# A change to a kernel

A Trainium2 kernel in raw Bass. Each change is traced through the code before it is run; then its result is given, and at the end why.

## The inputs

From the reference program:

~~~python
D_MODEL = 1024
BATCH = 1
SEQ = 512
DEPTH = 1
DEC_BATCH = 8
DEC_SEQ = 1
PAST_LEN = 2048
PAGE_SIZE = 128
MIX_WIDTH = D_MODEL
HEAD_DIM = 64
ATTN_WIDTH = MIX_WIDTH // 2
N_Q_HEADS = ATTN_WIDTH // HEAD_DIM
N_KV_HEADS = 2
GQA_GROUP = N_Q_HEADS // N_KV_HEADS
KV_WIDTH = N_KV_HEADS * HEAD_DIM
WINDOW = 128
GM_WIDTH = MIX_WIDTH - ATTN_WIDTH
GM_GROUPS = 4
GM_DIM = GM_WIDTH // GM_GROUPS
CHUNK = 128
D_FF = 2816
PLE_DIM = 256
IN_COLS = ATTN_WIDTH + 2 * KV_WIDTH + 2 * GM_WIDTH
SPLITS = (ATTN_WIDTH, ATTN_WIDTH + KV_WIDTH, ATTN_WIDTH + 2 * KV_WIDTH,
          ATTN_WIDTH + 2 * KV_WIDTH + GM_WIDTH)
RMS_EPS = 1e-6
LN_EPS = 1e-5
ATTN_SCALE = HEAD_DIM ** -0.5
kernel_name = "hymba_swa_sink_gmlp_macaron_step"
_drawn_inputs = setup_inputs
def setup_inputs(seed: int = 0) -> dict:
    key = jax.random.key(seed)
    ks = iter(jax.random.split(key, 40))
    f32 = jnp.float32
    L, D, F = DEPTH, D_MODEL, D_FF
    def nrm(shape, scale):
        return jax.random.normal(next(ks), shape, f32) * scale
    def gain(shape):
        return 1.0 + nrm(shape, 0.05)
    return {
        "x_prompt": nrm((BATCH, SEQ, D), 1.0),
        "x_sample": nrm((DEC_BATCH, DEC_SEQ, D), 1.0),
        "cache_k_win": nrm((L, DEC_BATCH, WINDOW, N_KV_HEADS, HEAD_DIM), 1.0),
        "cache_v_win": nrm((L, DEC_BATCH, WINDOW, N_KV_HEADS, HEAD_DIM), 1.0),
        "p_prompt": nrm((L, BATCH, SEQ, PLE_DIM), 1.0),
        "p_sample": nrm((L, DEC_BATCH, DEC_SEQ, PLE_DIM), 1.0),
        "g_ffn1": gain((L, D)),
        "w1_ffn1": nrm((L, D, F), D ** -0.5),
        "w3_ffn1": nrm((L, D, F), D ** -0.5),
        "w2_ffn1": nrm((L, F, D), F ** -0.5),
        "g_mix": gain((L, D)),
        "w_in": nrm((L, D, IN_COLS), D ** -0.5),
        "b_in": nrm((L, IN_COLS), 0.02),
        "attn_sinks": nrm((L, N_Q_HEADS), 0.5),
        "gm_ln_g": gain((L, GM_WIDTH)),
        "gm_ln_b": nrm((L, GM_WIDTH), 0.02),
        "gm_w_s": nrm((L, GM_GROUPS, CHUNK, CHUNK), CHUNK ** -0.5),
        "gm_b_s": 1.0 + nrm((L, GM_GROUPS, CHUNK), 0.1),
        "w_out": nrm((L, MIX_WIDTH, D), MIX_WIDTH ** -0.5),
        "b_out": nrm((L, D), 0.02),
        "g_ffn2": gain((L, D)),
        "w1_ffn2": nrm((L, D, F), D ** -0.5),
        "w3_ffn2": nrm((L, D, F), D ** -0.5),
        "w2_ffn2": nrm((L, F, D), F ** -0.5),
        "g_ple": gain((L, D)),
        "w_ple_gate": nrm((L, D, D), D ** -0.5),
        "w_ple_proj": nrm((L, PLE_DIM, D), PLE_DIM ** -0.5),
        "g_final": gain((D,)),
    }
def setup_inputs(seed=0):
    import zlib
    import numpy as np
    out = dict(_drawn_inputs(seed))
    spreads = {}
    factors = {'attn_sinks': 8.0, 'gm_ln_b': 2.855, 'b_out': 3.337, 'g_ffn2': 3.458, 'g_ple': 169.957}
    for name, (base, spread) in spreads.items():
        noise = np.random.default_rng([zlib.crc32(name.encode()), seed]).standard_normal(out[name].shape)
        drawn = base * np.exp(spread * noise) if base else spread * noise
        out[name] = __import__('jax').numpy.asarray(drawn.astype(out[name].dtype))
    for name, factor in factors.items():
        out[name] = (out[name] * factor).astype(out[name].dtype)
    return out
~~~

## The kernel

This version passes the check below. Parts that the changes do not touch are left out, as marked.

~~~python
import collections
from contextlib import ExitStack
import concourse.bass as bass
from concourse import mybir
F32 = mybir.dt.float32
F32R = mybir.dt.float32r
I32 = mybir.dt.int32
ALU = mybir.AluOpType
ACT = mybir.ActivationFunctionType
AX_X = mybir.AxisListType.X
P = 128
D, FF, PLE = 1024, 2816, 256
TP, TS = 512, 8
T = TP + TS
HALF = T // 2
NB = TP // P
KD, KF, KP = D // P, FF // P, PLE // P
HD, NQ, NKV, GQ = 64, 8, 2, 4
GM, GG = 512, 4
# ... lines 20 to 29 left out
Y_BANKS = (1, 0, (4, 2), (7, 5), 3)
ROW_BANK = 6
TOKEN_BANK = (5, 3)
N_WHOLE = KD - 3
N_TOKEN = 2
CUT = N_TOKEN * P
ROW0, ROW = N_WHOLE * P, (KD - N_WHOLE) * P
# ... lines 37 to 41 left out
N_IN = 14
# ... lines 43 to 59 left out
H_SLOT = (2, 3, 0, 1, 2, 3, 0, 1, 2, 3, 0)
# ... lines 61 to 71 left out
N_STD = 8
# ... lines 73 to 80 left out
def ffn_steps():
    loads = ffn_loads()
    steps = []
# ... lines 84 to 100 left out
    def put(n, place, *what):
        at[(n, place)] = at.get((n, place), []) + list(what)
# ... lines 103 to 110 left out
    for n, (kind, p, i) in enumerate(UNITS):
# ... lines 112 to 124 left out
        kind, p, i = UNITS[n]
# ... lines 126 to 186 left out
def last_keys(s):
    if s == 0:
        return [("in", u) for u in range(N_IN)]
    return [("gate", 0), ("proj", 0), ("proj", 1)] + [("gate", m) for m in range(1, KD)]
def weight_plan(steps):
# ... lines 192 to 204 left out
        for key in (last_keys(0) + [("out", m) for m in range(KD)] if s == 0 else last_keys(1)):
# ... lines 206 to 209 left out
    def tile(key, s_, parts=1):
# ... lines 211 to 217 left out
    for s in range(2):
        half = 1
        for kind, *arg in ffn_loads():
# ... lines 221 to 233 left out
            elif kind == "last":
# ... lines 235 to 243 left out
                tile(last_keys(s)[0], (MIX_SLOTS, LAST_SLOTS)[s][0])
            else:
                for r, t in enumerate(arg[0]):
                    key = ("up", s, t)
# ... lines 248 to 250 left out
        if s == 0:
            keys = last_keys(0) + [("out", m) for m in range(KD)]
# ... lines 253 to 255 left out
        else:
            for n, key in enumerate(last_keys(1)[1:], 1):
                tile(key, LAST_SLOTS[n])
    return done, cell, slot, free, raw, index
def mixer_steps():
    extra = {
        (1, 3): [("stat_sum",)],
        (1, 4): [("cache_turn",)],
# ... lines 264 to 272 stand in the diff
        (9, 7): [("s_copy",)],
        (10, 2): [("s_turn",)],
        (10, 3): [("s_max",)],
# ... lines 276 to 278 left out
        (11, 4): [("s_pt",), ("norm_stats", 3), ("norm_sums",)],
# ... lines 280 to 282 left out
        (12, 4): [("spatial", 0), ("gm", 0)],
        (12, 6): [("gm_lo", 0)],
        (12, 7): [("spatial", 1)],
        (13, 0): [("gm", 1)],
        (13, 2): [("gm_lo", 1)],
        (13, 4): [("spatial", 2)],
        (13, 6): [("gm", 2)],
    }
    def put(u, k, *stages):
        extra[(u, k)] = list(stages) + extra.get((u, k), [])
    for u, name in enumerate(IN_ORDER[:-1]):
        if name[0] == "g":
# ... lines 295 to 301 stand in the diff
        put(u + 1, 1, ("p_scale", i))
        put(u + 1, 3, ("p_turn", i, 0))
        put(u + 1, 5, ("p_turn", i, 1))
        put(u + 1, 7, ("values", i))
        put(u + 2, 2, ("o_take", i))
    steps = []
    for u in range(14):
        for k in range(KD):
            steps += extra.pop((u, k), [])
            steps.append(("gemm", u, k))
# ... lines 312 to 318 stand in the diff
    steps = mixer_steps()
    ffn = ffn_steps()
    done, cell, slot, free, raw, index = weight_plan(ffn)
    with ExitStack() as ctx:
# ... lines 323 to 342 left out
        ones = sb("ones", [P, P])
# ... lines 344 to 354 left out
                w_raw = sb("w_raw", [P, 14, 512], scope=under)
            wl = sb("w_lo", [P, 14, 512], F32R, s)
# ... lines 357 to 377 left out
        with ExitStack() as s:
# ... lines 379 to 389 left out
            mix_hi = sb("mix_hi", [P, 8, T], F32R, s)
# ... lines 391 to 394 left out
            ws_t = sb("ws_t", [P, GG, P], scope=s)
            bs_all = sb("bs_all", [P, GG, P], scope=s)
# ... lines 397 to 402 left out
            with ExitStack() as early:
                ws_rows = sb("ws_rows", [P, GG, P], scope=early)
            sp = sb("sp", [P, T], scope=s)
            sps = (sp, diag)
            s_p = sb("s_p", [64, W + 1], scope=s)
# ... lines 408 to 413 stand in the diff
            st = sb("st", [P, 32], scope=s)
            bn = sb("bn", [P, NB + 1, GG, 6], scope=s)
            mv = sb("mv", [P, NB + 1, 2], scope=s)
            w00 = sb("w00", [TS, GG], scope=s)
            w00_diag = sb("w00_diag", [TS, GG, TS], scope=s)
# ... lines 419 to 425 left out
            s_sp = sb("s_sp", [P, GG, TS], scope=s)
# ... lines 427 to 442 left out
        ps = ctx.enter_context(nc.psum_tensor("ps", [P, 8, 512], F32))
        raw_in = [sem(f"raw_in{i}") for i in range(10)]
        w_hi_ready, w_lo_ready = sem("w_hi_ready"), sem("w_lo_ready")
# ... lines 446 to 454 left out
        x_ready = sem("x_ready")
# ... lines 456 to 470 left out
        w_negated, last_lo, out_lo = sem("w_negated"), sem("last_lo"), sem("out_lo")
        next_lo = sem("next_lo")
# ... lines 473 to 482 left out
        ws_turned, ws_taken, ws_ready = sem("ws_turned"), sem("ws_taken"), sem("ws_ready")
        g_turned, g_taken = sem("g_turned"), sem("g_taken")
        kv_turned, kv_taken = sem("kv_turned"), sem("kv_taken")
        ws_summed, bs_ready = sem("ws_summed"), sem("bs_ready")
# ... lines 487 to 495 left out
        gm_ready, gm_hi, gm_lo = sem("gm_ready"), sem("gm_hi"), sem("gm_lo")
# ... lines 497 to 509 left out
        xf_ready = sem("xf_ready")
        y_turned = sem("y_turned")
        y_ready, y_right_ready = [sem(f"y_ready{b}") for b in range(NB + 1)], sem("y_right_ready")
        out_done = sem("out_done")
# ... lines 514 to 538 left out
        def w_part(s, n, k_half, m):
            kind, p, i = UNITS[n]
            if kind == "up":
# ... lines 542 to 550 left out
        def slot_read(s, p):
            before = [q for q in range(p) if H_SLOT[q] == H_SLOT[p]]
            if not before:
                return done[("up", s, N_STD - 1)]
# ... lines 555 to 559 left out
        def flat(ap):
            return ap.rearrange("p a t -> p (a t)")
        def banks(first, step):
# ... lines 563 to 574 stand in the diff
                                                  and key not in next_first)}
        def lo_wait(eng, key):
            if key in by_pool:
# ... lines 578 to 580 left out
            elif key in first_out:
                eng.wait_ge(out_lo, first_out.index(key) + 1)
            elif key in next_first:
                eng.wait_ge(next_lo, next_first.index(key) + 1)
            elif key in first_up:
                eng.wait_ge(up_lo, first_up.index(key) + 1)
            elif key in late_gates:
                eng.wait_ge(gate_lo, late_gates.index(key) + 1)
            else:
                i = summed.index(key)
                eng.wait_ge(lo_in[i % 2], 16 * (i // 2 + 1))
        def std_source(key):
            if key[0] == "up":
# ... lines 594 to 605 left out
        def std_key(s, arg):
            kind, *rest = arg
            if kind == "next":
                return last_keys(s)[rest[0]]
            return (kind, s, *rest)
# ... lines 611 to 619 left out
        def _(sp_):
# ... lines 621 to 683 left out
            for r0, name in ((C_LNG, "gm_ln_g"), (C_LNB, "gm_ln_b")):
                sp_.dma_start(rows[r0:r0 + GG, :], a[name][0].rearrange("(k p) -> k p", p=P)).then_inc(rows_in, 16)
            load_ffn(0, 2)
            def store_windows():
                sp_.wait_ge(kv_taken, 4)
                sp_.dma_start(o["v_win_prompt"][0, 0].rearrange("w h d -> w (h d)"), v_rows[:, NB - 1, :]
                              ).then_inc(out_done, 16)
                sp_.dma_start(o["k_win_prompt"][0, 0].rearrange("w h d -> w (h d)"), k_rows[:, 0, :]
                              ).then_inc(out_done, 16)
                sp_.dma_start(o["v_win_sample"][0, :, W - 1].rearrange("b h d -> b (h d)"), v_rows[0:TS, NB, :]
                              ).then_inc(out_done, 16)
                sp_.dma_start(o["k_win_sample"][0, :, W - 1].rearrange("b h d -> b (h d)"), k_rows[0:TS, 1, :]
                              ).then_inc(out_done, 16)
            def load_mixer():
# ... lines 698 to 713 left out
                for dst, src in ((o["k_win_sample"], a["cache_k_win"]), (o["v_win_sample"], a["cache_v_win"])):
                    sp_.dma_start(dst[0, :, 0:W - 1].rearrange("b w h d -> b (w h d)"),
                                  src[0, :, 1:W].rearrange("b w h d -> b (w h d)")).then_inc(out_done, 16)
# ... lines 717 to 745 left out
            sp_.wait_ge(out_done, 16 * 8)
# ... lines 747 to 750 left out
            for key in last_keys(1)[1:]:
                if key == ("gate", 4):
# ... lines 753 to 762 stand in the diff
            sp_.wait_ge(y_ready[NB], 1)
            sp_.dma_start(o["y_sample"].rearrange("b t (k c) -> k (b t) c", k=KD), y_s[:]).then_inc(out_done, 16)
            sp_.wait_ge(out_done, 16 * 14)
        @block.scalar
        def _(act):
            def split_hi(key):
                act.wait_ge(raw_in[slot[key]], raw[key])
                nc.scalar.activation(w_at(wh, key), w_at(w_raw, key), ACT.Copy).then_inc(w_hi_ready, 1)
                if key in summed:
                    act.wait_ge(w_hi_ready, index[key] + 1)
                    nc.scalar.activation(w_at(wl, key), w_at(wh, key).bitcast(F32), ACT.Copy,
                                         scale=-1.0).then_inc(w_negated, 1)
            def x_hi(stat, m):
                act.wait_ge(x_ready, 8 * stat + m - 7)
                nc.scalar.activation(xg[stat][0][:, m, :], x[:, m, :], ACT.Copy,
                                     scale=col(8 * stat + m)).then_inc(xg_hi_ready, 1)
            def square(stat, m, bufs):
                act.wait_ge(x_ready, 8 * stat + m - 7)
                act.wait_ge(sq_added, max(9 * stat + m - 7 - len(bufs), 9 * stat - 8))
                nc.scalar.activation(bufs[m % len(bufs)][:], x[:, m, :], ACT.Square).then_inc(sq_made, 1)
            def spread(stat):
                act.wait_ge(stat_spread, stat + 1)
                nc.scalar.activation(rstd[:, 0:TP], ps[:, 6, :], ACT.Copy).then_inc(rstd_ready, 1)
                nc.scalar.activation(rstd[:, TP:T], ps[:, 7, 8:8 + TS], ACT.Copy).then_inc(rstd_ready, 1)
            def ffn_stage(s):
                for kind, *arg in ffn:
# ... lines 789 to 801 left out
                    elif kind == "xo_hi":
# ... lines 803 to 808 left out
                        nc.scalar.activation(xo_at(xo_hi, op), xo_at(xo_raw, op),
                                             ACT.Copy).then_inc(xo_hi_ready, 1)
                    elif kind == "w_hi_a":
# ... lines 812 to 814 left out
                        nc.scalar.activation(w_cells(wh, s, j, "a11"), w_cells(w_raw, s, j, "a11"),
                                             ACT.Copy).then_inc(unit_hi, 1)
                    elif kind == "w_hi_13":
                        j, = arg
                        act.wait_ge(w_summed, 4 * (N_UNIT * s + j) + 2)
                        nc.scalar.activation(w_cells(wh, s, j, "s1", 2), w_cells(w_raw, s, j, "s1", 2),
                                             ACT.Copy).then_inc(unit_hi, 1)
                    elif kind == "w_hi_24":
                        j, = arg
                        act.wait_ge(w_summed, 4 * (N_UNIT * s + j) + 4)
                        nc.scalar.activation(w_cells(wh, s, j, "s2", 2), w_cells(w_raw, s, j, "s2", 2),
                                             ACT.Copy).then_inc(unit_hi, 1)
# ... lines 827 to 837 left out
                    elif kind == "w_hi_22":
# ... lines 839 to 843 left out
                        nc.scalar.activation(w_cells(wh, s, j, "a22"), w_second(s, j, 1), ACT.Copy).then_inc(unit_hi, 1)
# ... lines 845 to 871 left out
                    elif kind == "h_hi":
# ... lines 873 to 876 left out
                        nc.scalar.activation(flat(hop_hi[:, H_SLOT[p], 0:n, :]), flat(hop[:, H_SLOT[p], 0:n, :]),
                                             ACT.Copy).then_inc(h_hi_ready, 1)
                    elif kind == "hs_hi":
# ... lines 880 to 882 left out
                        nc.scalar.activation(flat(hop_hi[:, H_SLOT[p], 3:7, :]), flat(hop[:, H_SLOT[p], 3:7, :]),
                                             ACT.Copy).then_inc(hs_hi_ready, 1)
                    elif kind == "x_hi":
                        x_hi(2 * s + 1, *arg)
                    elif kind == "sq":
                        m, = arg
                        stat = 2 * s + 1
                        act.wait_ge(x_ready, 8 * stat + m - 7)
# ... lines 891 to 899 left out
                    elif kind == "p_split" and s:
                        act.wait_ge(p_ready, KP)
                        nc.scalar.activation(p_hi[:], p_t[:], ACT.Copy).then_inc(pple_hi, 1)
# ... lines 903 to 935 left out
            split_hi(("up", 0, 2))
# ... lines 937 to 940 left out
            for kind, *arg in steps:
                if kind == "gemm" and arg[1] == (2 if arg[0] < 6 else 5) and 2 < arg[0] < 13:
                    split_hi(mix_keys[arg[0] + 2])
                elif kind == "gemm" and arg == [12, 7]:
                    split_hi(("out", 1))
                elif kind == "gemm" and arg == [13, 5]:
# ... lines 947 to 949 left out
                elif kind == "cache_turn":
                    act.wait_ge(cache_turned, 1)
                    nc.scalar.activation(cache_k_t[:], ps[:, 4:6, :].rearrange("p a (b w) -> p (a b) w", w=W),
                                         ACT.Copy).then_inc(cache_taken, 1)
                elif kind == "ws_turn":
# ... lines 955 to 960 stand in the diff
                    c = {"q": C_Q, "k": C_K, "v": C_V, "u": C_U, "g": C_G}[name[0]] + j
                    act.wait_ge(z_scaled, u + 1)
                    if name[0] in "ug":
# ... lines 964 to 972 left out
                elif kind == "gelu_mid":
                    act.wait_ge(gelu_arg, n_gelu)
                    nc.scalar.activation(tb, tb, ACT.Tanh, scale=GELU_C).then_inc(gelu_tanh, 1)
                elif kind == "g_turn":
                    g, bank = arg[0], 4
                    act.wait_ge(g_turned, g + 1)
                    nc.scalar.activation(g_rows[:, 0:NB, g * P:(g + 1) * P],
                                         ps[:, bank, :].rearrange("p (b c) -> p b c", c=P), ACT.Copy)
                    nc.scalar.activation(g_rows[0:TS, NB, g * P:(g + 1) * P], ps[0:TS, bank + 1, 0:P],
                                         ACT.Copy).then_inc(g_taken, 1)
                elif kind == "scores" and arg[0] == 0:
                    nc.scalar.activation(s_st[:, 6:7], ones[0:64, 0:1], ACT.Exp)
                elif kind == "kv_turn":
                    act.wait_ge(kv_turned, 1)
                    nc.scalar.activation(v_rows[:, 0:NB, :], ps[:, 6, :].rearrange("p (b c) -> p b c", c=P),
                                         ACT.Copy).then_inc(kv_taken, 1)
                    nc.scalar.activation(v_rows[0:TS, NB, :], ps[0:TS, 7, 0:P], ACT.Copy).then_inc(kv_taken, 1)
                    nc.scalar.activation(k_rows[:, 0, :], ps[:, 7, P:2 * P], ACT.Copy).then_inc(kv_taken, 1)
                    nc.scalar.activation(k_rows[0:TS, 1, :], ps[0:TS, 7, 2 * P:3 * P], ACT.Copy).then_inc(kv_taken, 1)
# ... lines 992 to 1000 left out
                elif kind == "p_turn":
# ... lines 1002 to 1004 left out
                    nc.scalar.activation(probs_t[:, b, :, 0:kn, :],
                                         ps[:, 6, :].rearrange("p (c k q) -> p c k q", c=NKV, k=2)[:, :, 0:kn, :],
                                         ACT.Copy).then_inc(probs_taken, 1)
                elif kind == "o_take":
# ... lines 1009 to 1011 left out
                    nc.scalar.activation(mix_hi[:, i // 2, part], ps[:, 7, part], ACT.Copy).then_inc(o_hi, 1)
                elif kind == "spatial" and arg[0] >= 2:
                    b = arg[0] - 2
                    act.wait_ge(g_normed, b + 1)
                    if b == 0:
                        act.dma_start(o["gm_v_prompt"][0, 0], gv_rows[:, b, :]).then_inc(out_done, 16)
                    else:
                        act.dma_start(o["gm_v_sample"][0].rearrange("b t c -> (b t) c"), gv_rows[0:TS, b, :]
                                      ).then_inc(out_done, 16)
                elif kind == "gm":
                    g = arg[0]
                    act.wait_ge(gm_ready, g + 1)
                    nc.scalar.activation(mix_hi[:, 4 + g, :], sps[g % 2][:], ACT.Copy, scale=0.5).then_inc(gm_hi, 1)
# ... lines 1025 to 1029 left out
                elif kind == "s_take":
                    act.wait_ge(s_out, 1)
                    for c in range(NKV):
                        part = slice(c * HD, (c + 1) * HD)
                        nc.scalar.activation(mix_hi[part, 0:4, TP:T],
                                             s_o[part, :, c * GQ:(c + 1) * GQ].rearrange("p s j -> p j s"),
                                             ACT.Copy).then_inc(s_hi, 1)
# ... lines 1037 to 1042 left out
            act.wait_ge(out_done, 16 * 8)
# ... lines 1044 to 1046 left out
            for m in range(N_WHOLE):
# ... lines 1048 to 1054 left out
                act.wait_ge(x_ready, 24 + m + 1)
                nc.scalar.activation(sq[:], x[:, m, :], ACT.Square).then_inc(sq_made, 1)
            t = slice(CUT, T)
            for m in range(N_WHOLE, KD):
# ... lines 1059 to 1062 left out
                act.wait_ge(x_ready, 24 + m + 1)
                nc.scalar.activation(sq[:, t], x[:, m, t], ACT.Square).then_inc(sq_made, 1)
            def token_gate(b):
                act.wait_ge(last_made, KD - N_WHOLE + b + 1)
# ... lines 1067 to 1070 left out
            act.wait_ge(x_ready, 24 + KD + 1)
            nc.scalar.activation(ta[:, 0:ROW], x_t[:, 0, :], ACT.Square, accum_out=token_sums[:, 0:1]).then_inc(sq_made, 1)
            token_gate(1)
            def y_rows(b):
                nc.scalar.activation(y[:, b, 0:512], ps[:, Y_BANKS[b], :], ACT.Copy, scale=rs[:, b:b + 1]
                                     ).then_inc(y_ready[b], 1)
            act.wait_ge(rs_ready, 1)
            act.wait_ge(y_turned, 1)
            y_rows(0)
            for b in range(N_TOKEN, NB):
                for h in range(2):
                    act.wait_ge(y_turned, 2 * b + h - 1)
                    nc.scalar.activation(y[:, b, h * 512:(h + 1) * 512], ps[:, Y_BANKS[b][h], :],
                                         ACT.Copy, scale=rs[:, b:b + 1]).then_inc(y_ready[b], 1)
            act.wait_ge(y_turned, 7)
            nc.scalar.activation(y_s[:], ps[0:KD * TS, Y_BANKS[NB], 0:P], ACT.Copy, scale=rs[0:KD * TS, NB:NB + 1]
                                 ).then_inc(y_ready[NB], 1)
# ... lines 1088 to 1100 stand in the diff
                    src = std_source(key)
                    pool.wait_ge(w_negated, i + 1)
                    if i > 1:
# ... lines 1104 to 1108 left out
                nc.gpsimd.tensor_tensor(w_at(wl, key), w_at(w_raw, key), w_at(wh, key).bitcast(F32),
                                        ALU.subtract).then_inc(w_lo_ready, 1)
# ... lines 1111 to 1119 left out
            def ffn_stage(s):
                for kind, *arg in ffn:
                    if kind == "w" or kind == "hi" and std_key(s, arg) in summed and of_stage(s, arg):
# ... lines 1123 to 1140 left out
            nc.gpsimd.memset(ones[:], 1.0).then_inc(consts_ready, 1)
# ... lines 1142 to 1158 left out
            for kind, *arg in steps:
# ... lines 1160 to 1169 left out
                elif kind == "ws_turn":
                    pool.wait_ge(ws_taken, 1)
                    nc.gpsimd.affine_select(out=ws_t[:], in_=ws_t[:], compare_op=ALU.is_ge, fill=0.0, base=0,
                                            pattern=[[0, GG], [1, P]], channel_multiplier=-1).then_inc(ws_ready, 1)
# ... lines 1174 to 1189 left out
        def _(dve):
# ... lines 1191 to 1221 left out
            def x_lo(stat, m):
                dve.wait_ge(xg_hi_ready, 8 * stat + m + 1)
                nc.vector.scalar_tensor_tensor(out=xg[stat][1][:, m, :], in0=x[:, m, :], scalar=col(8 * stat + m),
                                               in1=xg[stat][0][:, m, :].bitcast(F32),
                                               op0=ALU.mult, op1=ALU.subtract).then_inc(xg_lo_ready, 1)
# ... lines 1227 to 1235 left out
            def ffn_stage(s):
                if s:
                    dve.wait_ge(out_done, 16 * 8)
                for kind, *arg in ffn:
                    if kind == "lo" and arg[0] == "last":
                        key = std_key(s, arg)
# ... lines 1242 to 1248 stand in the diff
                                                ALU.subtract).then_inc(next_lo, 1)
                    elif kind == "swi_a":
                        f, = arg
# ... lines 1252 to 1256 left out
                        dve.wait_ge(unit_done, done[("up", s, 2 * f)])
                        nc.vector.tensor_tensor(halves(ta), pair(STD_PAIR[2 * f]), halves(rstd[:]),
                                                ALU.mult).then_inc(a_ready, 1)
                    elif kind == "swi_b":
# ... lines 1261 to 1264 left out
                        dve.wait_ge(unit_done, done[("up", s, 2 * f + 1)])
# ... lines 1266 to 1304 left out
                    elif kind == "xo_lo":
# ... lines 1306 to 1308 left out
                        nc.vector.tensor_tensor(xo_at(xo_lo, op), xo_at(xo_raw, op), xo_at(xo_hi, op).bitcast(F32),
                                                ALU.subtract).then_inc(xo_lo_ready, 1)
                    elif kind == "w_sum13":
# ... lines 1312 to 1320 left out
                        nc.vector.tensor_tensor(w_cells(w_raw, s, j, "s3"), w_second(s, j, 0),
                                                w_cells(w_raw, s, j, "a11"), ALU.subtract).then_inc(w_summed, 1)
                    elif kind == "w_sum24":
# ... lines 1324 to 1326 left out
                        nc.vector.tensor_tensor(w_cells(w_raw, s, j, "s2"),
                                                w_cells(w_raw, s, j, "s1"),
                                                w_cells(w_raw, s, j, "a11"), ALU.subtract).then_inc(w_summed, 1)
# ... lines 1330 to 1502 left out
            for kind, *arg in steps:
# ... lines 1504 to 1572 left out
                elif kind == "o_take":
# ... lines 1574 to 1576 left out
                    nc.vector.tensor_tensor(mix_lo[:, i // 2, part], ps[:, 7, part],
                                            mix_hi[:, i // 2, part].bitcast(F32), ALU.subtract).then_inc(o_lo, 1)
                elif kind == "norm_stats":
# ... lines 1580 to 1584 left out
                elif kind == "norm_sums":
                    dve.wait_ge(stats_made, GG * (NB + 1))
# ... lines 1587 to 1595 left out
                elif kind == "norm":
                    b = arg[0]
                    n = P if b < NB else TS
# ... lines 1599 to 1604 stand in the diff
                        nc.vector.scalar_tensor_tensor(out=bs_all[:, g, :], in0=ps[:, 4, g * P:(g + 1) * P],
                                                       scalar=col(C_LNB + g), in1=bs_all[:, g, :], op0=ALU.mult,
                                                       op1=ALU.add).then_inc(bs_ready, 1)
                elif kind == "spatial":
                    g = arg[0]
                    dve.wait_ge(spatial_made, g + 1)
                    if g > 1:
                        dve.wait_ge(gm_lo, g - 1)
                    elif g:
                        dve.wait_ge(stat_spread, 2)
                    dve.wait_ge(bs_ready, GG)
                    if g == 0:
                        link(nc.vector.tensor_copy(s_sp[:].rearrange("p g s -> p (g s)"), ps[:, 5, 384:384 + GG * TS]))
# ... lines 1618 to 1624 left out
                elif kind == "gm":
                    g = arg[0]
                    dve.wait_ge(spatial_taken, g + 1)
                    dve.wait_ge(gelu_done, GG + g + 1)
                    nc.vector.tensor_tensor(sps[g % 2][:], sps[g % 2][:], gu[:, g % 2, :], ALU.mult).then_inc(gm_ready, 1)
                elif kind == "gm_lo":
                    g = arg[0]
                    dve.wait_ge(gm_hi, g + 1)
                    nc.vector.scalar_tensor_tensor(out=mix_lo[:, 4 + g, :], in0=sps[g % 2][:], scalar=0.5,
                                                   in1=mix_hi[:, 4 + g, :].bitcast(F32), op0=ALU.mult,
                                                   op1=ALU.subtract).then_inc(gm_lo, 1)
# ... lines 1636 to 1677 left out
                elif kind == "s_lo":
                    for c in range(NKV):
                        part = slice(c * HD, (c + 1) * HD)
                        dve.wait_ge(s_hi, c + 1)
                        nc.vector.tensor_tensor(mix_lo[part, 0:4, TP:T],
                                                s_o[part, :, c * GQ:(c + 1) * GQ].rearrange("p s j -> p j s"),
                                                mix_hi[part, 0:4, TP:T].bitcast(F32), ALU.subtract).then_inc(s_lo, 1)
            for m in range(KD):
                dve.wait_ge(unit_done, done[("out", m)])
                nc.vector.scalar_tensor_tensor(out=halves(x[:, m, :]), in0=pair((m + 1) % 3), scalar=col(C_BOUT + m),
                                               in1=halves(x[:, m, :]), op0=ALU.add,
                                               op1=ALU.add).then_inc(x_ready, 1)
# ... lines 1690 to 1712 left out
            for m in range(N_WHOLE):
# ... lines 1714 to 1719 left out
                if 1 <= m <= 4:
                    key = late_gates[m - 1]
                    dve.wait_ge(w_hi_ready, index[key] + 1)
                    nc.vector.tensor_tensor(w_at(wl, key), w_at(w_raw, key), w_at(wh, key).bitcast(F32),
                                            ALU.subtract).then_inc(gate_lo, 1)
# ... lines 1725 to 1728 left out
                nc.vector.scalar_tensor_tensor(out=x[:, m, :], in0=tq, scalar=0.5, in1=x[:, m, :], op0=ALU.mult,
                                               op1=ALU.add).then_inc(x_ready, 1)
                dve.wait_ge(x_ready, 24 + m + 1)
                nc.vector.tensor_scalar(xf[:, m, :], x[:, m, :], col(C_FIN + m), None, ALU.mult).then_inc(xf_ready, 1)
            t = slice(CUT, T)
            for i, m in enumerate(range(N_WHOLE, KD)):
# ... lines 1735 to 1741 left out
                nc.vector.scalar_tensor_tensor(out=x[:, m, t], in0=tq[:, t], scalar=0.5, in1=x[:, m, t], op0=ALU.mult,
                                               op1=ALU.add).then_inc(x_ready, 1)
                dve.wait_ge(x_ready, 24 + m + 1)
                nc.vector.tensor_scalar(xf[:, m, t], x[:, m, t], col(C_FIN + m), None, ALU.mult).then_inc(xf_ready, 1)
            dve.wait_ge(xf_ready, KD)
            nc.vector.tensor_copy(sample_xf.rearrange("p (k t) -> p k t", k=KD), xf[:, :, TP:T]
                                  ).then_inc(samples_packed, 1)
            dve.wait_ge(sq_added, 28 + N_WHOLE + 2)
# ... lines 1750 to 1759 left out
            def token_add(b):
                nc.vector.scalar_tensor_tensor(out=x_t[:, b, :], in0=tq[:, 0:ROW], scalar=0.5, in1=ps[:, ROW_BANK, 0:ROW],
                                               op0=ALU.mult, op1=ALU.add).then_inc(x_ready, 1)
                dve.wait_ge(x_ready, 24 + KD + b + 1)
            def token_mean(b):
                link(nc.vector.scalar_tensor_tensor(out=var[:, b:b + 1], in0=token_sums[:, b:b + 1], scalar=1.0 / D,
                                                    in1=row_mean[:, b:b + 1], op0=ALU.mult, op1=ALU.add))
            def token_rows(b):
                nc.vector.scalar_tensor_tensor(out=y[:, b, ROW0:D], in0=x_t[:, b, :], scalar=rs[:, b:b + 1], in1=g_row[:],
# ... lines 1769 to 1775 stand in the diff
            c = slice(0, NB + 1)
            n = KD * TS
            nc.vector.tensor_scalar(row_mean, ps[:, LAST_STAT_BANK, 0:N_TOKEN], 1.0 / D, RMS_EPS, ALU.mult, ALU.add)
            nc.vector.tensor_scalar(var[0:n, NB:NB + 1], ps[0:n, LAST_STAT_BANK, NB:NB + 1], 1.0 / D, RMS_EPS,
                                    ALU.mult, ALU.add)
            link(nc.vector.tensor_scalar(var[:, N_TOKEN:NB], ps[:, LAST_STAT_BANK, N_TOKEN:NB], 1.0 / D, RMS_EPS,
# ... lines 1782 to 1792 left out
                if i < 2:
                    link(step)
            step.then_inc(rs_ready, 1)
# ... lines 1796 to 1804 stand in the diff
            token_mean(1)
            b = slice(1, 2)
            nc.vector.tensor_scalar(var[:, 7:8], var[:, b], -0.5, None, ALU.mult)
# ... lines 1808 to 1819 left out
            dve.wait_ge(y_turned, 8)
            middle_rows(1)
        @block.tensor
        def _(pe):
# ... lines 1824 to 1854 left out
            def product(s, n, r):
# ... lines 1856 to 1867 left out
                if r == 1:
# ... lines 1869 to 1872 left out
                    elif n == N_UNIT - 1:
                        pe.wait_ge(x_ready, 16 * s + 5)
# ... lines 1875 to 1894 left out
                for k in range(kn):
                    if kind == "up":
                        hi = xo_hi[:, op, k, :]
                        lo = xo_t4_lo[:, k, :] if op == T4 else xo_lo[:, op, k, :]
                    else:
                        p = DN_CHUNKS[c][k]
                        hi, lo = hop_hi[:, H_SLOT[p], op, :], hop_lo[:, H_SLOT[p], op, :]
# ... lines 1902 to 2078 left out
            for kind, *arg in steps:
                if kind == "gemm":
                    u, k = arg
                    key = ("in", u)
                    if k == 0:
                        if u < 2:
                            pe.wait_ge(x_ready, 7 + u)
# ... lines 2086 to 2099 left out
                elif kind == "out":
                    m, k = arg
                    key = ("out", m)
                    if k == 0:
# ... lines 2104 to 2107 left out
                        elif m == 1:
                            pe.wait_ge(spatial_taken, GG)
                        else:
                            pe.wait_ge(z_scaled, 14)
                    if m == 0 and k >= 4:
                        pe.wait_ge(gm_lo, k - 3)
# ... lines 2114 to 2127 left out
                elif kind == "ws_turn":
                    pe.wait_ge(ws_in, 16)
                    pe.wait_ge(rstd_ready, 4)
                    for g in range(GG):
                        ins = turn(ps[:, 6, g * P:(g + 1) * P], ws_rows[:, g, :])
                    ins.then_inc(ws_turned, 1)
                elif kind == "g_turn":
                    g = arg[0]
                    bank = 4
                    pe.wait_ge(gelu_done, g + 1)
                    pe.wait_ge(masked, sum(1 for u in ITEM_UNIT if u <= IN_ORDER.index(f"g{g}") + 1))
                    for b in range(NB):
# ... lines 2140 to 2149 stand in the diff
                    for b in range(NB):
                        turn(ps[:, 6, b * P:(b + 1) * P], v_t[:, b * P:(b + 1) * P])
                    pe.transpose(ps[0:TS, 7, 0:P], v_t[:, TP:T], ident[:])
                    turn(ps[:, 7, P:2 * P], k_t[:, TP - P:TP])
                    pe.transpose(ps[0:TS, 7, 2 * P:3 * P], k_t[:, TP:T], ident[:]).then_inc(kv_turned, 1)
                elif kind == "scores":
# ... lines 2156 to 2165 left out
                    if i == 5:
                        pe.wait_ge(bs_ready, GG)
# ... lines 2168 to 2204 left out
                elif kind == "spatial":
                    g = arg[0]
                    pe.wait_ge(g_centred, NB + 1)
                    pe.wait_ge(ws_ready, 1)
# ... lines 2209 to 2247 left out
            for m in range(2, KD):
                key = ("out", m)
                if m > 2:
                    lo_wait(pe, key)
                    pe.wait_ge(x_ready, 8 + m - 2)
# ... lines 2253 to 2256 left out
            pe.wait_ge(x_ready, 16 + 7)
            unit(("gate", 0), xg[3], 0, ready=(xg_lo_ready, 24))
            pe.wait_ge(pple_lo, 1)
            for i in range(2):
                key = ("proj", i)
                lo_wait(pe, key)
                for q in range(4):
# ... lines 2264 to 2266 left out
                    elif m == 0:
                        pe.wait_ge(x_ready, 16 + 8)
# ... lines 2269 to 2311 left out
            def sum_of(src, b, first, last):
                return pe.matmul(ps[:, LAST_STAT_BANK, b:b + 1], src[:, b * P:(b + 1) * P], ones[:, 0:1],
                                 start=first, stop=last, skip_group_check=True)
            def turn_rows(b):
                for m in range(N_WHOLE, KD):
                    ins = turn(ps[:, ROW_BANK, (m - N_WHOLE) * P:(m - N_WHOLE + 1) * P], x[:, m, b * P:(b + 1) * P])
                return ins
            def turn_back(b, bank, ks):
                for i, k in enumerate(ks):
                    ins = turn(ps[:, bank, i * P:(i + 1) * P], xf[:, k, b * P:(b + 1) * P])
                return ins
            def turn_middle(b):
                return turn(ps[:, ROW_BANK, ROW:512], xf[:, N_WHOLE - 1, b * P:(b + 1) * P])
# ... lines 2325 to 2330 stand in the diff
            pe.wait_ge(sq_made, 24 + KD)
            for b in range(N_TOKEN, NB):
                sum_of(ssq, b, True, False)
                sum_of(sq, b, False, True)
            pe.wait_ge(samples_packed, 2)
            pe.matmul(ps[0:KD * TS, LAST_STAT_BANK, NB:NB + 1], sample_sq, ones[:, 0:1],
                      start=True, stop=True, skip_group_check=True).then_inc(stat_summed, 1)
# ... lines 2338 to 2346 stand in the diff
            for b in range(N_TOKEN, NB):
                for h in range(2):
                    turn_back(b, Y_BANKS[b][h], range(4 * h, 4 * h + 4)).then_inc(y_turned, 1)
            pe.wait_ge(gate_ready, KD + 2)
# ... lines 2351 to 2357 stand in the diff
        "g_ffn2", "w1_ffn2", "w3_ffn2", "w2_ffn2", "g_ple", "w_ple_gate", "w_ple_proj", "g_final"]
_OUTS = [("y_prompt", (1, TP, D)), ("y_sample", (TS, 1, D)), ("k_win_prompt", (1, 1, W, NKV, HD)),
         ("v_win_prompt", (1, 1, W, NKV, HD)), ("k_win_sample", (1, TS, W, NKV, HD)),
# ... lines 2361 to 2378 left out
~~~

## The check

Each version is built for the chip and then run in the instruction-level simulator with its race detector on. The run must end, and the outputs must be finite and agree with the reference within bounds. A version can fail by a data race, a semaphore race, a deadlock, NaN or inf, wrong values, a read of memory that it has not written, or a refusal by the build. The simulator fills memory that was never written with NaN and refuses most reads of bytes that still belong to an earlier tile.

## Change 1, to the kernel above

~~~diff
--- before.py
+++ after.py
@@ -264,9 +264,9 @@
         (2, 1): [("stat_spread",), ("evac", 0), ("evac", 1)],
         (3, 1): [("ws_turn",)],
         (3, 5): [("kv_turn",)],
-        (7, 7): [("ws_sum",)],
+        (7, 7): [("ws_lo",), ("ws_sum",)],
         (5, 4): [("norm_stats", 0)],
-        (7, 4): [("norm_stats", 1)],
+        (7, 4): [("ws_hi",), ("norm_stats", 1)],
         (9, 4): [("norm_stats", 2)],
         (9, 3): [("s_build",)],
         (9, 5): [("s_scores",)],
@@ -295,7 +295,7 @@
             put(u + 2, 0, ("g_turn", int(name[1])))
         if name[0] in "ug":
             put(u + 1, 6, ("gelu_end", u))
-            put(u + 1, 3, ("gelu_mid", u))
+            put(u + 1, 2 if u == 12 else 3, ("gelu_mid", u))
     for i, u in enumerate(ITEM_UNIT):
         put(u, 3, ("scores", i))
         put(u, 6, ("soft", i))
@@ -312,7 +312,7 @@
         if u > 1:
             steps.append(("evac", u))
     assert not extra, extra
-    steps += [("gm_lo", 2), ("spatial", 3), ("out", 0, 0), ("out", 0, 1), ("gelu_mid", 13)]
+    steps += [("gm_lo", 2), ("out_lo",), ("spatial", 3), ("out", 0, 0), ("out", 0, 1), ("gelu_mid", 13)]
     steps += [("out", 0, k) for k in range(2, 7)] + [("out", 1, k) for k in range(7)] + [("out", 2, 0)]
     return steps + [("gelu_end", 13), ("gm", 3), ("gm_lo", 3), ("out", 0, 7), ("out", 1, 7)]
 def hybrid_decoder_layer(nc, a, o):
@@ -408,6 +408,7 @@
             s_new = sb("s_new", [64, 64], scope=s)
             s_pt = sb("s_pt", [P, 64], scope=s)
             mix_lo = sb("mix_lo", [P, 8, T], F32R, s)
+            ws_t_hi, ws_t_lo, ws_ones = mix_hi[:, 4, 0:GG * P], mix_lo[:, 4, 0:GG * P], mix_lo[:, 5, 0:P]
             v_rows = sb("v_rows", [P, NB + 1, P], scope=s)
             k_rows = sb("k_rows", [P, 2, P], scope=s)
             sink = sb("sink", [P, NQ], scope=s)
@@ -563,12 +564,12 @@
             return ps[:, first:first + step + 1:step, 0:HALF]
         last_index = {key: i for i, key in enumerate(key for key in index if key[0] == "last")}
         summed = [("up", 0, n) for n in range(4, N_STD)] + last_keys(0)[:1]
-        summed += [("up", 1, n) for n in range(3, N_STD)] + last_keys(1)[:2] + last_keys(1)[3:6]
+        summed += [("up", 1, n) for n in range(3, N_STD - 2)] + last_keys(1)[:1] + last_keys(1)[3:6]
         first_out = [("in", u) for u in range(3, 8)] + [("in", u) for u in range(8, N_IN)] + [("out", m) for m in range(3)]
-        low_steps = [("gemm", 1, 6), ("gemm", 1, 7), ("gemm", 3, 7), ("gemm", 4, 7), ("gemm", 5, 7)] + [("gemm", u - 2, 7) for u in range(8, N_IN)] + [("gemm", 12, 7), ("gemm", 13, 2), ("out", 0, 4)]
+        low_steps = [("gemm", 1, 6), ("gemm", 1, 7), ("gemm", 3, 7), ("gemm", 4, 7), ("gemm", 5, 7)] + [("gemm", u - 2, 7) for u in range(8, N_IN)] + [("gemm", 12, 7), ("out_lo",), ("out", 0, 4)]
         late_gates = [("gate", m) for m in range(4, KD)]
         first_up = [("up", 0, n) for n in range(4)]
-        next_first = last_keys(0)[1:3] + last_keys(1)[2:3]
+        next_first = last_keys(0)[1:3] + [("up", 1, n) for n in range(N_STD - 2, N_STD)] + last_keys(1)[1:3]
         by_pool = {key: i for i, key in enumerate(key for key in index if key[0] != "last"
                                                   and key not in summed and key not in first_out
                                                   and key not in late_gates and key not in first_up
@@ -753,10 +754,10 @@
                     sp_.wait_ge(unit_done, done[("gate", 0)])
                     sp_.dma_start(g_row[:], a["g_final"][ROW0:D].partition_broadcast(P)).then_inc(g_in, 16)
                 load(key, std_source(key))
-            sp_.wait_ge(y_right_ready, 1)
-            sp_.dma_start(o["y_prompt"][0, 0:P, ROW0:D], y[:, 0, ROW0:D]).then_inc(out_done, 16)
-            sp_.wait_ge(y_ready[0], 2)
-            sp_.dma_start(o["y_prompt"][0, 0:P, 0:ROW0], y[:, 0, 0:ROW0]).then_inc(out_done, 16)
+            sp_.wait_ge(y_right_ready, 2)
+            sp_.dma_start(o["y_prompt"][0, 0:P, 512:D], y[:, 0, 512:D]).then_inc(out_done, 16)
+            sp_.wait_ge(y_ready[0], 1)
+            sp_.dma_start(o["y_prompt"][0, 0:P, 0:512], y[:, 0, 0:512]).then_inc(out_done, 16)
             for b in range(N_TOKEN, NB):
                 sp_.wait_ge(y_ready[b], 2)
                 sp_.dma_start(o["y_prompt"][0, b * P:(b + 1) * P, :], y[:, b, :]).then_inc(out_done, 16)
@@ -955,6 +956,10 @@
                     act.wait_ge(ws_turned, 1)
                     nc.scalar.activation(ws_t[:], ps[:, 6, :].rearrange("p (g s) -> p g s", g=GG),
                                          ACT.Copy).then_inc(ws_taken, 1)
+                elif kind == "ws_hi":
+                    act.wait_ge(ws_ready, 1)
+                    nc.scalar.activation(ws_ones, ones[:], ACT.Copy)
+                    nc.scalar.activation(ws_t_hi, ws_t[:].rearrange("p g t -> p (g t)"), ACT.Copy).then_inc(ws_ready, 1)
                 elif kind == "evac":
                     u, name = arg[0], IN_ORDER[arg[0]]
                     j = int(name[1:] or 0)
@@ -1088,13 +1093,13 @@
             act.wait_ge(y_turned, 8)
             act.wait_ge(rs_ready, 2)
             y_rows(1)
-            act.wait_ge(y_right_ready, 2)
-            act.wait_ge(y_ready[1], 2)
+            act.wait_ge(y_right_ready, 4)
+            act.wait_ge(y_ready[1], 1)
             act.dma_start(o["y_prompt"][0, P:2 * P, :], y[:, 1, :]).then_inc(out_done, 16)
         @block.gpsimd
         def _(pool):
             def split_lo(key):
-                if key in first_out or key in first_up:
+                if key in first_out or key in first_up or key in next_first:
                     return
                 if key in summed:
                     i = summed.index(key)
@@ -1242,7 +1247,7 @@
                         dve.wait_ge(w_hi_ready, index[key] + 1)
                         nc.vector.tensor_tensor(w_at(wl, key), w_at(w_raw, key), w_at(wh, key).bitcast(F32),
                                                 ALU.subtract).then_inc(last_lo, 1)
-                    elif kind == "lo" and std_key(s, arg) in next_first:
+                    elif kind in ("lo", "w") and std_key(s, arg) in next_first:
                         key = std_key(s, arg)
                         dve.wait_ge(w_hi_ready, index[key] + 1)
                         nc.vector.tensor_tensor(w_at(wl, key), w_at(w_raw, key), w_at(wh, key).bitcast(F32),
@@ -1599,6 +1604,10 @@
                     v = g_rows[0:n, b, :]
                     nc.vector.tensor_scalar(v, v, mv[0:n, b, 0:1], rs[0:n, b:b + 1], ALU.subtract,
                                             ALU.mult).then_inc(g_centred, 1)
+                elif kind == "ws_lo":
+                    dve.wait_ge(ws_ready, 2)
+                    nc.vector.tensor_tensor(ws_t_lo, ws_t[:].rearrange("p g t -> p (g t)"), ws_t_hi.bitcast(F32),
+                                            ALU.subtract).then_inc(ws_ready, 1)
                 elif kind == "ws_sum":
                     dve.wait_ge(ws_summed, 1)
                     for g in range(GG):
@@ -1769,7 +1778,7 @@
                                                op0=ALU.mult, op1=ALU.mult).then_inc(y_right_ready, 1)
             def middle_rows(b):
                 nc.vector.tensor_scalar(y[:, b, 512:ROW0], ps[:, ROW_BANK, ROW:512], rs[:, b:b + 1], None, ALU.mult
-                                        ).then_inc(y_ready[b], 1)
+                                        ).then_inc(y_right_ready, 1)
             token_gated(0)
             dve.wait_ge(stat_summed, 4)
             token_add(0)
@@ -1796,9 +1805,9 @@
             dve.wait_ge(rs_ready, 1)
             dve.wait_ge(g_in, 16)
             token_rows(0)
+            middle_rows(0)
             token_gated(1)
             dve.wait_ge(y_turned, 2)
-            middle_rows(0)
             token_add(1)
             link(nc.vector.tensor_tensor_reduce(out=ta[:, 0:ROW], in0=x_t[:, 1, :], in1=x_t[:, 1, :], scale=1.0, scalar=0.0,
                                                 op0=ALU.mult, op1=ALU.add, accum_out=token_sums[:, 1:2]))
@@ -2140,10 +2149,10 @@
                         turn(ps[:, bank, b * P:(b + 1) * P], g_t[:, b * P:(b + 1) * P])
                     pe.transpose(ps[0:TS, bank + 1, 0:P], g_t[:, TP:T], ident[:]).then_inc(g_turned, 1)
                 elif kind == "ws_sum":
-                    pe.wait_ge(ws_ready, 1)
+                    pe.wait_ge(ws_ready, 3)
                     pe.wait_ge(masked, sum(1 for u in ITEM_UNIT if u <= 7))
-                    pe.matmul(ps[:, 4, :], ones[:], ws_t[:].rearrange("p g t -> p (g t)"), start=True,
-                              stop=True).then_inc(ws_summed, 1)
+                    pe.matmul(ps[:, 4, :], ws_ones, ws_t_hi, start=True, stop=False)
+                    pe.matmul(ps[:, 4, :], ws_ones, ws_t_lo, start=False, stop=True).then_inc(ws_summed, 1)
                 elif kind == "kv_turn":
                     pe.wait_ge(z_done, 2)
                     pe.wait_ge(ws_taken, 1)
@@ -2325,6 +2334,8 @@
             token_unit(0)
             pe.wait_ge(rstd_ready, 8)
             turn_rows(0)
+            pe.wait_ge(xf_ready, N_WHOLE)
+            turn_middle(0)
             pe.wait_ge(sq_added, 28 + N_WHOLE + 2)
             for b in range(N_TOKEN):
                 sum_of(ssq, b, True, True)
@@ -2338,9 +2349,8 @@
             token_unit(1)
             pe.wait_ge(xf_ready, KD)
             pe.wait_ge(z_ready, KD)
-            turn_back(0, Y_BANKS[0], range(N_WHOLE - 1))
-            pe.wait_ge(x_ready, 24 + KD + 1)
-            turn_middle(0).then_inc(y_turned, 1)
+            turn_back(0, Y_BANKS[0], range(N_WHOLE - 1)).then_inc(y_turned, 1)
+            pe.wait_ge(y_right_ready, 2)
             turn_rows(1).then_inc(y_turned, 1)
             pe.wait_ge(rs_ready, 1)
             pe.wait_ge(gate_ready, KD + 1)
@@ -2351,7 +2361,6 @@
             pe.transpose(ps[0:KD * TS, Y_BANKS[NB], 0:P], sample_xf, ident[:]).then_inc(y_turned, 1)
             turn_back(1, Y_BANKS[1], range(N_WHOLE - 1))
             pe.wait_ge(x_ready, 24 + KD + 2)
-            pe.wait_ge(y_ready[0], 2)
             turn_middle(1).then_inc(y_turned, 1)
 _INS = ["x_prompt", "x_sample", "cache_k_win", "cache_v_win", "p_prompt", "p_sample", "g_ffn1", "w1_ffn1", "w3_ffn1",
         "w2_ffn1", "g_mix", "w_in", "b_in", "attn_sinks", "gm_ln_g", "gm_ln_b", "gm_w_s", "gm_b_s", "w_out", "b_out",
~~~

### Trace

1. Hunks in order.
 - `extra`: adds `ws_hi` at (7,4) and `ws_lo` at (7,7), ahead of `ws_sum`.
 - `gelu_mid` for u=12 moves from (13,3) to (13,2).
 - A new step `("out_lo",)` is placed after `("gm_lo", 2)`.
 - Aliases `ws_t_hi` = mix_hi slot 4, `ws_t_lo` = mix_lo slot 4, `ws_ones` = mix_lo slot 5.
 - `summed`, `low_steps`, `next_first`: up 1/6, up 1/7 and proj 0 change list; out 1's low part changes step.
 - SP: y row-block 0 is stored as 512:D and 0:512, with new counts on `y_right_ready` and `y_ready[0]`.
 - ACT: the `ws_hi` body, and final waits 4 and 1.
 - Pool: `split_lo` returns for `next_first`.
 - DVE: "w" accepted beside "lo"; the `ws_lo` body; `middle_rows` increments `y_right_ready` and moves up.
 - PE: `ws_sum` becomes two F32R matmuls into bank 4; `turn_middle(0)` moves up; waits are changed or removed.

2. Count on `ws_ready`. Pool's affine_select makes it 1. ACT does `act.wait_ge(ws_ready, 1)` and its second copy makes it 2. DVE does `dve.wait_ge(ws_ready, 2)` and makes it 3. PE waits 3. Each increment waits for the one before, so no value can be met by a different increment. PE's `spatial` wait of 1 comes after its own wait of 3.

3. Is `ws_ones` complete at PE's read? Its copy carries no increment; the next ACT copy does. The Trainium skill's PSUM page calls the ScalarE queue strict FIFO and says an engine-attached update fires on completion. The signalled copy follows the `ws_ones` copy in that queue, and DVE's third increment comes after it.

4. Shapes and dtypes. T = 520, so `mix_hi[:, 4, 0:512]` lies inside its row. `ws_t` flattened is [P,512]. Both matmul operands are F32R tiles written by copies or subtracts into F32R, as the other hi/lo operands are. The output is 512 fp32, one bank. start=True then start=False is a single group in bank 4, giving hi+lo times an exact 1.0. The values equal the former product closely.

5. Who else owns mix slots 4 and 5? `o_take` writes slot i//2 and `s_take` writes 0:4. The `gm` step g=0 writes mix_hi slot 4 at (12,4) after `gm_ready`. DVE raises that after its own `dve.wait_ge(ws_summed, 1)` in `ws_sum`, so PE's reads are complete. `gm_lo` 0 and 1 on DVE overwrite mix_lo slots 4 and 5, also after that wait.

6. Could the earlier first write to these slots hit FFN-stage tenants? ACT reaches it behind ws_turned, then ws_taken, then Pool's select; PE's turn is after its whole FFN stage in program order. `mix_lo` is declared after the `early` scope closes. `sp` (2080 bytes) comes first and is larger than the 2048 of `ws_rows`. The exact allocator layout is left out.

7. Is there a cycle at (7,7)? PE stands at `ws_sum` until DVE runs `ws_lo`. DVE's `ws_lo` needs only ACT's (7,4) copy, which needs only Pool's select from (3,1). Inside the (7,7) list `ws_lo` precedes `ws_sum`, so DVE does not wait on `ws_summed` first. No cycle.

8. `gelu_mid` 12. `put` prepends, so the (13,2) list is gelu_mid then gm_lo 1. evac 12 follows gemm (12,7) and gm 1 is at (13,0), both earlier. ACT's `gelu_arg` wait therefore depends on earlier work. gm_lo 1 needs ACT's gm 1, already ahead in the ACT queue.

9. `out_lo`. `first_out` has 5+6+3 = 14 entries and `low_steps` has 5+6+3 = 14, in pairs; out 1 pairs with `("out_lo",)`, which stands before `("out", 0, 4)` in the steps, so the order holds. out 1's high half is split by ACT at gemm (12,7). PE first needs it at ("out",1,0), later in order. Could out 2's load wait for out 1's low part and so block gm 2? SP loads out 2 only after much earlier keys free their cells by ring order; the exact cell lines are left out.

10. `next_first`. The list becomes in 1, in 2, up 1/6, up 1/7, proj 0, proj 1. The DVE clause handles "w" for the ups through `std_key`, and "lo","next" for indices 1 and 2. The one `ffn` list already serves in 1 and in 2 with those "lo" steps in stage 0, so proj 0 has one in stage 1. Would Pool split these as well? The added `or key in next_first` returns first. Stage-0 "w" keys ("up",0,n) are absent from the list. The count on `next_lo` needs the ups before the nexts in stage 1; the step-list lines are left out, though the load order "up" then "last" is consistent with it.

11. Is `wl` free when DVE writes? ACT's `split_hi` waits only for `raw_in`, then writes `wh`; DVE's subtract waits `w_hi_ready` after that. The `late_gates` subtract stands on the same single wait, so the release must come before the load; that load line is left out. `lo_wait` recomputes its indices, and for `summed` the remaining keys keep ACT's order.

12. `turn_middle(0)` early. PE: `turn_rows(0)` fills bank 6 0:384, waits `xf_ready` 5, then fills 384:512 from xf[:,4]. The fifth `xf_ready` is m=4, since N_WHOLE = 5. Can that wait block? PE's next wait, `sq_added` 35, already needs the whole-tile squares of x, and xf(4) follows x(4) directly on DVE. Bank 6 is first read by DVE after `stat_summed` 4, which PE raises on its sample matmul after `turn_middle(0)`. MATMULs complete in order per the Trainium skill's TensorE page, so no bank collision.

13. Second use of bank 6. `turn_rows(1)` now waits `y_right_ready` 2, i.e. token_rows(0) and middle_rows(0). `token_add(0)` precedes both on DVE, so the removed `x_ready` wait is covered. The removed `y_ready[0]` wait before `turn_middle(1)` is covered too; `x_ready, 24 + KD + 2` remains there.

14. Cycle in the tail? For `y_right_ready` 2 DVE needs `stat_summed` 4, ACT's token sum, rs and g_in. PE did its part before the wait. `token_gated(1)` now follows middle_rows(0), and PE's `token_unit(1)` is already issued. Then y_turned = 1 from `turn_back(0)` releases ACT's `y_rows(0)` of bank 1, and y_turned = 2 from `turn_rows(1)` matches DVE's `dve.wait_ge(y_turned, 2)`. The totals 7 and 8 are unchanged.

15. Stores. SP's 512:D waits 2 on `y_right_ready`, which covers 512:640 and 640:1024. 0:512 waits `y_ready[0]` 1 from ACT. Row block 1 waits 4 and 1. Blocks 2 and 3 still get two increments each. The number of stores is unchanged, so `out_done` 14 holds.

16. Weighing. Every printed wait has its producer, and both reuse hazards close. The riskiest access is PE's overwrite of bank 6 by `turn_rows(1)`, closed by `pe.wait_ge(y_right_ready, 2)`. The `next_lo` order rests partly on unprinted step lines. A pass is forecast.

Verdict before the run: it passes the check (chance of passing: 84 in 100).

### Result

The version passed the check. It also gave the right result on a Trainium2 chip.

## Why change 1 passed

A near version failed with a data race:

~~~text
RaceCondition: Single-core race (core 0)
READ(w_raw) without proper synchronization with prior op WRITE(w_lo) which is DVE instruction #786, but this READ is only synchronized with DVE instructions through #777.
Prior Instruction I-5162 : DVE TensorTensor wait:S[w_hi_ready]>=39 out=[dt.float32r@w_lo_set+4096:[[7168, 128], [1, 1024]]] in=[dt.float32@w_raw_set+4096:[[7168, 128], [1, 1024]], dt.float32@w_hi_set+4096:[[7168, 128], [1, 1024]]] op=AluOpType.subtract  update:S[next_lo]++1
[cut]
~~~

From that version to this one:

~~~diff
--- before.py
+++ after.py
@@ -1100,5 +1100,5 @@
         def _(pool):
             def split_lo(key):
-                if key in first_out or key in first_up:
+                if key in first_out or key in first_up or key in next_first:
                     return
                 if key in summed:
~~~

The easiest place to break is the move of `("up", 1, 6)` and `("up", 1, 7)` into `next_first`. DVE now subtracts them through `kind in ("lo", "w")`, but Pool's `ffn_stage` also accepts `kind == "w"`. The line `if key in first_out or key in first_up or key in next_first:` makes Pool return, so each key has one writer of `wl`, counted on `next_lo`.

The near version differs only in that clause. There Pool falls through to its own `nc.gpsimd.tensor_tensor(w_at(wl, key), ...)`, a second read of `w_raw` and a second write of the same low half, with an extra `w_lo_ready` increment that `by_pool`, which excludes `next_first`, does not count.

The message names the DVE subtract I-5162, which raises `next_lo`, and a read synchronized only through DVE #777 instead of #786. Its 1024 elements fit an up key. The reading instruction is cut from the message, but Pool's extra subtract, which the missing clause lets in, reads `w_at(w_raw, key)`. The labels fit it: `w_raw` is declared in the inner scope `under` and `w_lo`, of the same size, directly after that scope, so the two share bytes, and DVE's write of `w_lo` overwrites the `w_raw` that Pool reads with no wait on that subtract.

The code decides this: one producer per key, and one semaphore counting it.

The early bank 6 reuse holds by `pe.wait_ge(y_right_ready, 2)`.

The trace in hindsight. The forecast was right. Step 10 decided it: it asked whether Pool splits these keys as well and closed that with `or key in next_first`, the very clause the near version lacks. Recounted: 14 entries in `first_out` and in `low_steps`, 6 in `next_first`, `sq_added` 35, `xf_ready` 5, four increments of `y_right_ready`. Steps 6, 9, 10 and 11 leaned in part on left-out lines: the allocator layout, the cells, the order of the stage steps, and the release before the load. The pass settles those doubts for the simulator, and the correct chip run agrees.

To carry over. When keys move from one engine's list to another's, check every step kind under which those keys arrive, and that the old engine skips them, so that no buffer gets a second writer without a wait on the first and each semaphore counts only its own keys.
